# A change to a kernel

A Trainium2 kernel in raw Bass. Each change is traced through the code before it is run; then its result is given, and at the end why.

## The inputs

From the reference program:

~~~python
D_MODEL = 2048
BATCH = 1
SEQ = 256
DEPTH = 1
D_MIX = D_MODEL
D_ATTN = D_MIX // 2
D_SSM = D_MIX - D_ATTN
HEAD_DIM = 64
N_Q_HEADS = D_ATTN // HEAD_DIM
N_KV_HEADS = 2
Q_PER_KV = N_Q_HEADS // N_KV_HEADS
D_KV = N_KV_HEADS * HEAD_DIM
WINDOW = 128
BLOCK = 128
NUM_BUCKETS = 32
MAX_DISTANCE = 128
SSM_GROUP = 16
N_SSM_GROUPS = D_SSM // SSM_GROUP
SSM_STATE = 64
DT_MIN = 0.001
DT_MAX = 0.1
N_EXPERT_GROUPS = 4
EXPERTS_PER_GROUP = 8
TOP_K = 2
D_FF_EXPERT = 512
D_IN_PROJ = D_ATTN + 2 * D_KV + D_SSM
EPS = 1e-6
NEG_INF = -1e30
kernel_name = "hymba_swa_s5_hiermoe_block"
_drawn_inputs = setup_inputs
def setup_inputs(seed: int = 0) -> dict:
    key = jax.random.key(seed)
    ks = jax.random.split(key, 32)
    f32 = jnp.float32
    nrm = lambda k, shape, scale: jax.random.normal(k, shape, f32) * scale
    L = DEPTH
    G, P, HG = N_SSM_GROUPS, SSM_STATE, SSM_GROUP
    NG, E, F = N_EXPERT_GROUPS, EXPERTS_PER_GROUP, D_FF_EXPERT
    lam_im = (jnp.pi * jnp.arange(P, dtype=f32))[None, None, :] + nrm(ks[6], (L, G, P), 0.01)
    log_dt = jax.random.uniform(ks[7], (L, G), f32, math.log(DT_MIN), math.log(DT_MAX))
    return {
        "x": nrm(ks[0], (BATCH, SEQ, D_MODEL), 1.0),
        "rel_bias_table": nrm(ks[1], (NUM_BUCKETS, N_Q_HEADS), 0.5),
        "g_norm_mix": 1.0 + nrm(ks[2], (L, D_MODEL), 0.02),
        "w_in": nrm(ks[3], (L, D_MODEL, D_IN_PROJ), D_MODEL ** -0.5),
        "attn_sinks": nrm(ks[4], (L, N_Q_HEADS), 0.5),
        "lam_re": -0.5 + nrm(ks[5], (L, G, P), 0.01),
        "lam_im": lam_im,
        "log_dt": log_dt,
        "ssm_b_re": nrm(ks[8], (L, G, P, HG), (2.0 * HG) ** -0.5),
        "ssm_b_im": nrm(ks[9], (L, G, P, HG), (2.0 * HG) ** -0.5),
        "ssm_c_re": nrm(ks[10], (L, G, HG, P), (2.0 * P) ** -0.5),
        "ssm_c_im": nrm(ks[11], (L, G, HG, P), (2.0 * P) ** -0.5),
        "ssm_d": nrm(ks[12], (L, G, HG), 1.0),
        "w_glu": nrm(ks[13], (L, D_SSM, D_SSM), D_SSM ** -0.5),
        "b_glu": nrm(ks[14], (L, D_SSM), 0.02),
        "g_attn_out": 1.0 + nrm(ks[15], (L, D_ATTN), 0.02),
        "g_ssm_out": 1.0 + nrm(ks[16], (L, D_SSM), 0.02),
        "w_out": nrm(ks[17], (L, D_MIX, D_MODEL), D_MIX ** -0.5),
        "g_norm_ffn": 1.0 + nrm(ks[18], (L, D_MODEL), 0.02),
        "w_router_group": nrm(ks[19], (L, D_MODEL, NG), D_MODEL ** -0.5),
        "b_router_group": nrm(ks[20], (L, NG), 0.01),
        "w_router_expert": nrm(ks[21], (L, NG, D_MODEL, E), D_MODEL ** -0.5),
        "b_router_expert": nrm(ks[22], (L, NG, E), 0.01),
        "w_gate": nrm(ks[23], (L, NG, E, D_MODEL, F), D_MODEL ** -0.5),
        "w_up": nrm(ks[24], (L, NG, E, D_MODEL, F), D_MODEL ** -0.5),
        "w_down": nrm(ks[25], (L, NG, E, F, D_MODEL), F ** -0.5),
        "g_final": 1.0 + nrm(ks[26], (D_MODEL,), 0.02),
    }
def setup_inputs(seed=0):
    import zlib
    import numpy as np
    out = dict(_drawn_inputs(seed))
    spreads = {}
    factors = {'attn_sinks': 3.529,
     'lam_re': 8.0,
     'b_glu': 6.556,
     'g_attn_out': 4.316,
     'g_ssm_out': 4.005,
     'g_norm_ffn': 3.786,
     'b_router_group': 4.876,
     'b_router_expert': 7.642,
     'g_final': 2.902}
    for name, (base, spread) in spreads.items():
        noise = np.random.default_rng([zlib.crc32(name.encode()), seed]).standard_normal(out[name].shape)
        drawn = base * np.exp(spread * noise) if base else spread * noise
        out[name] = __import__('jax').numpy.asarray(drawn.astype(out[name].dtype))
    for name, factor in factors.items():
        out[name] = (out[name] * factor).astype(out[name].dtype)
    return out
~~~

## The kernel

This version passes the check below. Parts that the changes do not touch are left out, as marked.

~~~python
from contextlib import ExitStack
import concourse.bass as bass
from concourse import mybir
F32 = mybir.dt.float32
I32 = mybir.dt.int32
ALU = mybir.AluOpType
ACT = mybir.ActivationFunctionType
AX = mybir.AxisListType.X
P = 128
D, T, TB = 2048, 256, 2
DC = D // P
NH, HD = 16, 64
W = 128
G, SC, NS = 64, 16, 64
# ... lines 15 to 18 left out
NE, NG, EG, FF = 32, 4, 8, 512
SLOTS = 2 * T
CAP = 64
XMAX = SLOTS // CAP
PADDED = SLOTS + CAP
RING, SLOT = 6, 4096
PRE = 2
N_WIN, N_GLU, N_OUT = 9, 2, 8
NPRE = N_WIN + N_GLU + N_OUT
# ... lines 28 to 38 left out
class Count:
    def __init__(self, sem):
        self.sem, self.n = sem, 0
    def inc(self, ins, by=1):
        self.n += by
        ins.then_inc(self.sem, by)
        return self.n
def hymba_block(nc, a, out):
    with ExitStack() as ctx:
        def sem(name):
            return ctx.enter_context(nc.semaphore(name))
        arena = ctx.enter_context(nc.sbuf_tensor("arena", [P, RING * SLOT + 2 * 9216 + 2 * 4096], F32))
        psum = ctx.enter_context(nc.psum_tensor("psum", [P, 8, 512], F32))
        skew = nc.dram_tensor("bias_skew", [NH, P, 384], F32, kind="Internal")
        def view(start, shape):
            n = 1
            for s in shape:
                n *= s
            v = arena[:, start:start + n]
            if len(shape) > 1:
                names = ["a", "b", "c", "d"][:len(shape)]
                v = v.rearrange(f"p ({' '.join(names)}) -> p {' '.join(names)}",
                                **dict(zip(names[1:], shape[1:])))
            return v
        def small(name, shape, dt=F32):
            return ctx.enter_context(nc.sbuf_tensor(name, [P] + shape, dt))
        ssm_params = ctx.enter_context(nc.sbuf_tensor("ssm_params", [P, 42 * NPAIR], F32))
        at = [0]
# ... lines 67 to 93 left out
        M0 = RING * SLOT
        u4 = view(M0, [NPAIR, NCH])
        BP = (M0 + 2048, BP1)
        bp_r = [view(b, [HP, Q, 2 * SC]) for b in BP]
        bp_i = [view(b + 2048, [HP, Q, 2 * SC]) for b in BP]
        z_r, z_i, tmp_a, tmp_b = ([view(b + 1024 * k, [HP, NCH]) for b in BP] for k in range(4))
        bt_r = view(M0 + 6144, [HP, P])
        bt_i = view(M0 + 8192, [HP, P])
        decay = view(M0 + 6144, [HP, NCH])
        cp_r = view(M0 + 10240, [HP, Q, 2 * SC])
        cp_i = view(M0 + 12288, [HP, Q, 2 * SC])
        toep = view(M0 + 14336, [HP, Q, 2 * SC])
        cos_t = view(M0 + 16384, [HP, NCH])
# ... lines 107 to 113 stand in the diff
        wr = view(M0, [DC, NG + NE])
        R1 = M0 + 18432
        x1 = view(R1, [TB, D])
        uT = view(R1, [8, T])
        qT = view(R1 + 2048, [8, T])
        R2 = R1 + 4096
        hT = view(R2, [DC, T])
# ... lines 121 to 136 stand in the diff
        ssm = view(R2 + 2048, [8, T])
        ssm_rs = view(M0 + 10240, [T])
        y_first = view(M0 + 7168, [4, T])
        ident, ones = small("ident", [P]), small("ones", [P])
        g_mix, g_ffn = small("g_mix", [DC]), small("g_ffn", [DC])
        g_attn, g_ssm = small("g_attn", [8]), small("g_ssm", [8])
        d_skip, b_glu = small("d_skip", [8]), small("b_glu", [8])
        sinks, b_rt = small("sinks", [NH]), small("b_rt", [NG + NE])
# ... lines 145 to 149 left out
        y_rows = ssm_params[:, 0:2 * 512].rearrange("p (b n) -> p b n", b=2)
# ... lines 151 to 153 left out
        landed = [sem(f"ring{k}_landed") for k in range(RING)]
        consumed = sem("ring_consumed")
        x_in, x_again = [sem("x_in0"), sem("x_in1")], sem("x_again")
        small_in, ssm_in, t5_in = sem("small_in"), sem("ssm_in"), sem("t5_in")
        router_in, gfin_in = sem("router_in"), sem("gfin_in")
        const_ready = sem("const_ready")
        pool_self = sem("pool_self")
        dve, act = sem("dve_self"), sem("act_self")
        x_sq = sem("x_sq")
        h_ready = sem("h_ready")
        hT_t, hT_ready = sem("hT_t"), sem("hT_ready")
        proj_out = sem("proj_out")
        table_ready, row_done, row_out, row_dma = sem("table_ready"), sem("row_done"), sem("row_out"), sem("row_dma")
        bias_in = sem("bias_in")
        ssm_mag, ssm_sin = sem("ssm_mag"), sem("ssm_sin")
        dt_ready, ang_ready = sem("dt_ready"), sem("ang_ready")
        u4_ready, u4_act = sem("u4_ready"), sem("u4_act")
        bp_ready, cp_ready = sem("bp_ready"), sem("cp_ready")
        bt_t, bt_out = sem("bt_t"), sem("bt_out")
        toep_zero, toep_mm, toep_out = sem("toep_zero"), sem("toep_mm"), sem("toep_out")
        v_mm, v_read = sem("v_mm"), sem("v_read")
        w_ready, y_mm, y_out = sem("w_ready"), sem("y_mm"), sem("y_out")
        sc_mm, sc_read, sc_ready = sem("sc_mm"), sem("sc_read"), sem("sc_ready")
        probs = sem("probs")
        normed, pt_t, pt_out, pv_mm, pv_out = (sem(n) for n in ("normed", "pt_t", "pt_out", "pv_mm", "pv_out"))
        asq_ready, asq_mm, asq_rt, attn_out = (sem(n) for n in ("asq_ready", "asq_mm", "asq_rt", "attn_out"))
        gelu_in, gelu_out = sem("gelu_in"), sem("gelu_out")
        glu_mm, glu_sig, ssq_ready, ssq_mm, ssq_rt, ssm_out = (sem(n) for n in (
            "glu_mm", "glu_sig", "ssq_ready", "ssq_mm", "ssq_rt", "ssm_out"))
        x1_out, x1_sq, x1_rt, h2_ready = (sem(n) for n in (
# ... lines 184 to 197 stand in the diff
        iota_c = view(keep + 72, [CAP])
        itab = ctx.enter_context(nc.sbuf_tensor("itab", [P, 80], I32))
        base_i, xexp_i, xbase_i, nx_i = itab[:, 0:32], itab[:, 32:40], itab[:, 40:48], itab[:, 48:49]
        rs = lambda o, shape: view(rt + o, shape)
        lg = rs(0, [TB, NG + NE])
        iota_s = view(R2 + 2048, [SLOTS])
        rev_iota = small("rev_iota", [NE])
        iota_e = small("iota_e", [NE])
# ... lines 206 to 216 left out
        both = rs(320, [TB, NE])
        slot_e = rs(384, [TB, NE])
        slot_t = rs(448, [TB, 2])
        big = rs(512, [XMAX, NE])
        big2 = rs(768, [XMAX, NE])
        nxt, xcum = rs(456, [NE]), view(keep + 320, [NE])
        prod4 = rs(320, [TB, EG, NG])
        rowf = view(keep + 296, [3, XMAX])
# ... lines 225 to 247 left out
        def _(sp):
            for b in range(TB):
                sp.dma_start(x1[:, b, :], a["x"][P * b:P * (b + 1), :]).then_inc(x_in[b], 16)
            def room(n):
                if n >= PRE:
                    sp.wait_ge(consumed, n - PRE + 1)
# ... lines 254 to 263 left out
            for k in range(N_OUT):
                room(n)
                cols = slice(256 * k, 256 * (k + 1))
                sp.dma_start(slot3(n % PRE, DC), a["w_out"].rearrange("(c p) n -> p c n", p=P)[:, :, cols]).then_inc(landed[n % PRE], 16)
                n += 1
                if k == 0:
                    sp.wait_ge(gelu_in, 2)
                    sp.wait_ge(sc_mm, 8)
                    for b in range(TB):
                        sp.dma_start(x1[:, b, :], a["x"][P * b:P * (b + 1), :]).then_inc(x_again, 16)
            def fetch(e, block_no, first=False):
                for k in range(RING):
# ... lines 276 to 279 left out
                    elif first:
                        sp.wait_ge(consumed, max(m for m in range(NPRE) if m % PRE == ring_of(k)) + 1)
                    else:
                        sp.wait_ge(consumed, NPRE + RING * (block_no - 1) + k + 1)
# ... lines 284 to 288 left out
            sp.wait_ge(routed, 1)
            nx = sp.value_load(nx_i[0:1, :], min_val=0, max_val=XMAX - 1)
# ... lines 291 to 294 left out
            for b in range(TB):
                sp.wait_ge(fin_ready, b + 1)
                sp.dma_start(out[P * b:P * (b + 1), :], result[:, b, :]).then_inc(stored, 16)
            sp.wait_ge(stored, 16 * TB)
        @block.gpsimd
        def _(pool):
            me = Count(pool_self)
            def link(ins):
                pool.wait_ge(pool_self, me.inc(ins))
            link(pool.memset(ident[:, :], 0.0))
            pool.affine_select(out=ident[:, :], in_=ident[:, :], compare_op=ALU.not_equal, fill=1.0, base=0,
                               pattern=[[-1, P]], channel_multiplier=1).then_inc(const_ready, 1)
            pool.memset(ones[:, :], 1.0).then_inc(const_ready, 1)
            pool.iota(iota_e[:, :], pattern=[[1, NE]], base=0, channel_multiplier=0,
                      allow_small_or_imprecise_dtypes=True).then_inc(const_ready, 1)
            pool.iota(rev_iota[:, :], pattern=[[-1, NE]], base=NE, channel_multiplier=0,
                      allow_small_or_imprecise_dtypes=True).then_inc(const_ready, 1)
# ... lines 312 to 316 left out
            for k in range(4):
                pool.dma_start(bias[:, 4 * k:4 * k + 4, :],
                               bass.AP(tensor=skew, offset=4 * k * P * 384 + P - 1,
# ... lines 320 to 330 left out
                pool.memset(toep[:], 0.0).then_inc(toep_zero, 1)
            pool.wait_ge(consumed, NPRE)
            link(pool.memset(tri[:, :], 1.0))
            pool.affine_select(out=tri[:, :], in_=tri[:, :], compare_op=ALU.is_gt, fill=0.0, base=0,
                               pattern=[[1, P]], channel_multiplier=-1).then_inc(const_ready, 1)
            pool.iota(iota_s[:, :], pattern=[[1, SLOTS]], base=0, channel_multiplier=0,
                      allow_small_or_imprecise_dtypes=True).then_inc(logit, 1)
            pool.iota(iota_c[:, :], pattern=[[1, CAP]], base=0, channel_multiplier=0,
# ... lines 339 to 354 stand in the diff
                window(base)
            nx = pool.value_load(nx_i[0:1, :], min_val=0, max_val=XMAX - 1)
            with pool.If(nx > 0):
                with pool.Fori(0, nx) as j:
                    base = pool.value_load(xbase_i[0:1, bass.ds(j, 1)], min_val=0, max_val=SLOTS)
                    pool.wait_ge(consumed, RING * j + (NPRE + 4 + RING * (NE - 1)))
                    window(base)
        @block.scalar
        def _(sc):
            nc_s = nc.scalar
            me = Count(act)
            def link(ins):
                sc.wait_ge(act, me.inc(ins))
# ... lines 368 to 374 left out
            for g in range(2):
                sc.dma_start(dt[64 * g:64 * g + 64, :], a["log_dt"][g:g + 1, :].partition_broadcast(64)).then_inc(ssm_in, 16)
            for name, tile in (("b_re", braw_r), ("b_im", braw_i), ("c_re", craw_r), ("c_im", craw_i)):
                sc.dma_start(tile[:, :, :], a[name]).then_inc(ssm_in, 16)
            sc.dma_start(sinks[:, :], a["sinks"].partition_broadcast(P)).then_inc(small_in, 16)
            sc.dma_start(b_rt[:, :], a["b_router"].partition_broadcast(P)).then_inc(small_in, 16)
# ... lines 381 to 385 left out
            nc_s.activation(stat[:, 4:6], stat[:, 2:4], ACT.Sqrt).then_inc(x_sq, 1)
            sc.wait_ge(small_in, 16 * 8)
            for c in (c for c in range(DC) if c // 2 % 2 == 0):
                sc.wait_ge(hT_t, c // 2 + 1)
                nc_s.activation(hT[:, c, :], psum[:, c // 2, T * (c % 2):T * (c % 2) + T], ACT.Copy, scale=g_mix[:, c:c + 1]).then_inc(hT_ready, 1)
            sc.wait_ge(row_done, 1)
            nc_s.copy(bias_row[0:NH, :], psum[0:NH, 7, 0:384]).then_inc(row_out, 1)
            sc.wait_ge(ssm_in, 16 * 8)
            nc_s.activation(dt[:, :], dt[:, :], ACT.Exp).then_inc(dt_ready, 1)
            sc.wait_ge(ssm_mag, 1)
            nc_s.activation(mag[:, :], mag[:, :], ACT.Exp).then_inc(ssm_mag, 1)
            sc.wait_ge(ang_ready, 1)
            nc_s.activation(sn[:, :], ang[:, :], ACT.Sin).then_inc(ssm_sin, 1)
            nc_s.activation(cs[:, :], ang[:, :], ACT.Sin, scale=0.5).then_inc(ssm_sin, 1)
            for n in range(4):
                sc.wait_ge(consumed, n + 1)
                nc_s.copy(uT[:, 2 * n:2 * n + 2, :], psum[:, n % 2, :].rearrange("p (a b) -> p a b", a=2)).then_inc(proj_out, 1)
            sc.wait_ge(proj_out, 4)
            for q in range(2, 4):
                for s in range(Q):
                    nc_s.copy(u4v[32 * s:32 * s + 32, q], uTs[32 * q:32 * q + 32, s]).then_inc(u4_act, 1)
            def kv_piece():
                sc.wait_ge(consumed, 5)
# ... lines 409 to 411 left out
                nc_s.copy(vv[:, :, :], psum[:, 0, T:2 * T].rearrange("p (a b) -> p a b", a=2)).then_inc(proj_out, 1)
            def transposed_b(half):
                if half == 1:
                    sc.wait_ge(w_ready, 1)
                for k in range(8):
                    sc.wait_ge(bt_t, 8 * half + k + 1)
                    dst = (bt_r if k % 2 == 0 else bt_i)[:, 4 * (k // 2):4 * (k // 2) + 4, :]
                    nc_s.copy(dst, psum[:, 2 + k % 4, :].rearrange("p (a b) -> p a b", a=4)).then_inc(bt_out, 1)
# ... lines 420 to 428 left out
            def q_pieces(n0, n1):
                for n in range(n0, n1):
                    sc.wait_ge(consumed, n + 1)
                    c = 2 * (n - 5)
                    nc_s.mul(qT[:, c:c + 2, :], psum[:, proj_bank(n), :].rearrange("p (a b) -> p a b", a=2), HD ** -0.5).then_inc(proj_out, 1)
            def ssm_outputs(half):
# ... lines 435 to 438 left out
                for q in range(4):
                    for t in range(Q):
                        dst = y[32 * q:32 * q + 32, :, :].rearrange("p c (t s) -> p s c t", s=Q)[:, t]
                        nc_s.copy(dst, src[32 * t:32 * t + 32, q]).then_inc(y_out, 1)
            def exps(b):
                sc.wait_ge(sc_ready, b + 1)
                s2, m2, a2, e2 = scores[b % 3], mxs[b % 2], sums[b % 2], esink[b % 2]
                for h in range(2):
                    nc_s.activation(s2[:, h, 0:W], s2[:, h, 0:W], ACT.Exp, bias=m2[:, h, 0:1], accum_out=a2[:, h, 0:1]).then_inc(probs, 1)
                    nc_s.activation(s2[:, h, W:3 * W], s2[:, h, W:3 * W], ACT.Exp, bias=m2[:, h, 1:2], accum_out=a2[:, h, 1:2]).then_inc(probs, 1)
                nc_s.activation(e2[:, :, :], e2[:, :, :], ACT.Exp).then_inc(probs, 1)
            def probs_back(b):
                for h in range(2):
                    sc.wait_ge(pt_t, 2 * b + h + 1)
                    nc_s.copy(scores[b % 3][:, h, :], psum[:, 6 + h, 0:3 * W]).then_inc(pt_out, 1)
            def attn_rows(b):
                sc.wait_ge(pv_mm, b + 1)
                nc_s.copy(attnT[:, b, :], psum[:, 1, 0:T]).then_inc(pv_out, 1)
            def gelu(half):
                sc.wait_ge(gelu_in, half + 1)
                ys = ssm[:, 4 * half:4 * half + 4, :]
                nc_s.activation(ys, ys, ACT.Gelu_apprx_tanh).then_inc(gelu_out, 1)
# ... lines 461 to 482 left out
            nc_s.activation(attn_rs[:, :], attn_rs[:, :], ACT.Sqrt).then_inc(asq_rt, 1)
            for c in range(8):
                sc.wait_ge(glu_mm, c + 1)
                nc_s.activation(sgate[:, c, :], psum[:, GLU_BANKS[c % 4], 0:T], ACT.Sigmoid, bias=b_glu[:, c:c + 1]).then_inc(glu_sig, 1)
            sc.wait_ge(ssq_mm, 2)
            nc_s.activation(ssm_rs[:, :], ssm_rs[:, :], ACT.Sqrt).then_inc(ssq_rt, 1)
            sc.wait_ge(ssm_out, 8)
            sc.dma_start(wr[:, :, :], a["w_router"]).then_inc(router_in, 16)
            for k in range(N_OUT):
                sc.wait_ge(x1_out, k + 1)
                for b in range(TB):
                    cols = slice(256 * k, 256 * (k + 1))
                    nc_s.activation(h2[:, b, cols], x1[:, b, cols], ACT.Square, accum_out=tok_sq[:, b, k:k + 1]).then_inc(x1_sq, 1)
            sc.wait_ge(x1_rt, 1)
            nc_s.activation(stat[:, 20:22], stat[:, 18:20], ACT.Sqrt).then_inc(x1_sq, 1)
            for c in (c for c in range(DC) if c // 2 % 2 == 0):
                sc.wait_ge(h2_t, c // 2 + 1)
                nc_s.activation(h2T[:, c, :], psum[:, c // 2, T * (c % 2):T * (c % 2) + T], ACT.Copy, scale=g_ffn[:, c:c + 1]).then_inc(h2_out, 1)
            sc.wait_ge(eexp, 1)
            nc_s.activation(gl_exp[:, :, :], gl_exp[:, :, :], ACT.Exp).then_inc(gexp, 1)
            nc_s.activation(m_diff[:, :, :], m_diff[:, :, :], ACT.Exp).then_inc(gexp, 1)
# ... lines 504 to 509 stand in the diff
                sc.wait_ge(consumed, RING * block_no + (NPRE + 6))
                nc_s.copy(y_rows[:, 0, :], psum[:, 2, :]).then_inc(y_copied, 1)
            with sc.Fori(0, NE) as e:
                expert(e)
            sc.wait_ge(routed, 1)
            nx = sc.value_load(nx_i[0:1, :], min_val=0, max_val=XMAX - 1)
# ... lines 516 to 528 stand in the diff
        @block.vector
        def _(v):
            me = Count(dve)
            nv = nc.vector
            def link(ins):
                v.wait_ge(dve, me.inc(ins))
            TT, TS, STT = nv.tensor_tensor, nv.tensor_scalar, nv.scalar_tensor_tensor
            v.wait_ge(t5_in, 32)
            nv.memset(table[32:33, :], NEG).then_inc(table_ready, 1)
            v.wait_ge(x_sq, 2)
            TS(stat[:, 2:4], stat[:, 0:2], 1.0 / D, EPS, ALU.mult, ALU.add).then_inc(h_ready, 1)
            v.wait_ge(x_sq, 3)
            link(nv.reciprocal(stat[:, 6:8], stat[:, 4:6]))
            for b in range(TB):
                TS(x1[:, b, :], x1[:, b, :], stat[:, 6 + b:7 + b], None, ALU.mult).then_inc(h_ready, 1)
            v.wait_ge(small_in, 16 * 8)
            for c in (c for c in range(DC) if c // 2 % 2 == 1):
                v.wait_ge(hT_t, c // 2 + 1)
                TS(hT[:, c, :], psum[:, c // 2, T * (c % 2):T * (c % 2) + T], g_mix[:, c:c + 1], None, ALU.mult).then_inc(hT_ready, 1)
# ... lines 548 to 550 left out
            link(TS(c1[:, :], ang[:, :], 1.0 / (2 * PI), MAGIC, ALU.mult, ALU.add))
# ... lines 552 to 554 left out
            TS(ang[:, :], ang[:, :], 3.1415925, -3.1415925, ALU.min, ALU.max).then_inc(ang_ready, 1)
# ... lines 556 to 597 left out
            for g in range(2):
                ps, cols = slice(64 * g, 64 * g + 64), slice(SC * g, SC * g + SC)
# ... lines 600 to 608 left out
            def input_matrix(half):
                js = slice(HP * half, HP * half + HP)
                for g in range(2):
                    ps, cols = slice(64 * g, 64 * g + 64), slice(SC * g, SC * g + SC)
# ... lines 613 to 626 left out
            def output_matrix(half, g):
# ... lines 628 to 630 left out
                ps, cols = slice(64 * g, 64 * g + 64), slice(SC * g, SC * g + SC)
# ... lines 632 to 640 left out
                STT(o_i, o_i, -1.0, tmp, ALU.mult, ALU.subtract).then_inc(cp_ready, 1)
# ... lines 642 to 688 left out
            def maxima(b):
# ... lines 690 to 704 left out
                TS(m2[:, :, :], m2[:, :, :], -1.0, None, ALU.mult).then_inc(sc_ready, 1)
            def normalise(b):
# ... lines 707 to 710 left out
                for h in range(2):
                    TS(s2[:, h, 0:W], s2[:, h, 0:W], r2[:, h, 0:1], None, ALU.mult).then_inc(normed, 1)
                    TS(s2[:, h, W:3 * W], s2[:, h, W:3 * W], r2[:, h, 1:2], None, ALU.mult).then_inc(normed, 1)
            def skip(half):
                v.wait_ge(y_out, 16 * (half + 1))
                if half == 0:
                    v.wait_ge(consumed, N_WIN)
# ... lines 718 to 751 left out
            TS(attn_rs[:, :], psum[:, 6, 0:T], 1.0 / (NH * HD), EPS, ALU.mult, ALU.add).then_inc(asq_mm, 1)
            v.wait_ge(asq_rt, 1)
            link(nv.reciprocal(attn_rs[:, :], attn_rs[:, :]))
            for c in range(8):
                STT(mixT[:, c, :], attnT[:, c, :], g_attn[:, c:c + 1], attn_rs[:, :], ALU.mult, ALU.mult).then_inc(attn_out, 1)
# ... lines 757 to 761 left out
            TS(ssm_rs[:, :], psum[:, 7, 0:T], 1.0 / (G * SC), EPS, ALU.mult, ALU.add).then_inc(ssq_mm, 1)
# ... lines 763 to 765 left out
            for c in range(8):
                STT(mixT[:, 8 + c, :], sgate[:, c, :], g_ssm[:, c:c + 1], ssm_rs[:, :], ALU.mult, ALU.mult).then_inc(ssm_out, 1)
            v.wait_ge(x_again, 32)
            for k in range(N_OUT):
                v.wait_ge(consumed, N_WIN + N_GLU + k + 1)
                xs = x1[:, :, 256 * k:256 * (k + 1)]
                TT(xs, psum[:, 2 * (k % 2):2 * (k % 2) + TB, 0:256], xs, ALU.add).then_inc(x1_out, 1)
            v.wait_ge(x1_sq, TB * N_OUT)
            link(nv.tensor_reduce(stat[:, 16:18], tok_sq[:, :, :], AX, ALU.add))
            TS(stat[:, 18:20], stat[:, 16:18], 1.0 / D, EPS, ALU.mult, ALU.add).then_inc(x1_rt, 1)
            v.wait_ge(x1_sq, TB * N_OUT + 1)
            link(nv.reciprocal(stat[:, 22:24], stat[:, 20:22]))
            for b in range(TB):
                TS(h2[:, b, :], x1[:, b, :], stat[:, 22 + b:23 + b], None, ALU.mult).then_inc(h2_ready, 1)
            for c in (c for c in range(DC) if c // 2 % 2 == 1):
                v.wait_ge(h2_t, c // 2 + 1)
                TS(h2T[:, c, :], psum[:, c // 2, T * (c % 2):T * (c % 2) + T], g_ffn[:, c:c + 1], None, ALU.mult).then_inc(h2_out, 1)
            v.wait_ge(router_mm, 1)
            link(TT(lg[:, :, :], psum[:, 0, 0:TB * 36].rearrange("p (b n) -> p b n", b=TB), bcast(b_rt[:, :], 1, TB), ALU.add))
            def first_max(dst, src, m, tmp, n):
# ... lines 786 to 789 left out
                link(nv.tensor_reduce(slot_t[:, :, 0], tmp, AX, ALU.max))
                link(TT(dst, r, bcast(slot_t[:, :, 0], 2, n), ALU.is_equal))
# ... lines 792 to 797 left out
            link(STT(e_sel[:, :, :], k_one[0][:, :, :], NEG, e_sel[:, :, :], ALU.mult, ALU.add))
# ... lines 799 to 801 left out
                link(TT(one32[k].rearrange("p b (g e) -> p b g e", g=NG), bcast(g_one[:, :, :], 3, EG),
                        bcast(k_one[k][:, :, :], 2, NG), ALU.mult))
            TT(both[:, :, :], one32[0][:, :, :], one32[1][:, :, :], ALU.add).then_inc(onehot_ready, 1)
            v.wait_ge(gexp, 2)
            link(nv.tensor_reduce(g_p[:, :, 0], gl_exp[:, :, :], AX, ALU.add))
            link(nv.reciprocal(g_p[:, :, :], g_p[:, :, :]))
            link(TS(w_top[:, :, 0], m_diff[:, :, 0], 1.0, None, ALU.add))
            link(nv.reciprocal(w_top[:, :, 0], w_top[:, :, 0]))
# ... lines 810 to 816 stand in the diff
            link(nv.tensor_copy(base_i[:, :], nxt[:, :]))
            link(TT(slot_e[:, :, :], psum[:, 1, 64:64 + TB * NE].rearrange("p (b e) -> p b e", b=TB), bcast(nxt[:, :], 1, TB), ALU.add))
# ... lines 819 to 824 stand in the diff
                sw = y_tmp[:, :]
                link(TS(sw, sel[:, b, :], w_top[:, b, 0:1], None, ALU.mult))
                link(TT(sel[:, b, :], sel[:, b, :], selw[:, b, :], ALU.add))
                STT(selw[:, b, :], selw[:, b, :], w_top[:, b, 1:2], sw, ALU.mult, ALU.add).then_inc(sel_ready, 1)
            b0 = big[:, 0, :]
            link(TS(xcum[:, :], counts[:, :], float(CAP), None, ALU.is_gt))
            for m in (2, 3):
                link(TS(b0, counts[:, :], float(m * CAP), None, ALU.is_gt))
                link(TT(xcum[:, :], xcum[:, :], b0, ALU.add))
            ends = big[:, 1, :]
            link(nv.tensor_tensor_scan(ends, ones[:, 0:NE], xcum[:, :], 0.0, ALU.mult, ALU.add))
# ... lines 836 to 838 left out
            jrow = bcast(iota_e[:, 0:XMAX], 2, NE)
            link(TT(big[:, :, :], bcast(xcum[:, :], 1, XMAX), jrow, ALU.is_le))
            link(TT(big2[:, :, :], bcast(iota_e2[:, :], 1, XMAX), jrow, ALU.is_gt))
            link(TT(big[:, :, :], big[:, :, :], big2[:, :, :], ALU.mult))
            link(TT(big2[:, :, :], big[:, :, :], bcast(iota_e[:, :], 1, XMAX), ALU.mult))
            link(nv.tensor_reduce(rowf[:, 0, :], big2[:, :, :], AX, ALU.add))
            link(nv.tensor_copy(xexp_i[:, :], rowf[:, 0, :]))
            link(TT(big2[:, :, :], jrow, bcast(xcum[:, :], 1, XMAX), ALU.subtract))
            link(TS(big2[:, :, :], big2[:, :, :], float(CAP), float(CAP), ALU.mult, ALU.add))
            link(TT(big2[:, :, :], big2[:, :, :], big[:, :, :], ALU.mult))
            link(nv.tensor_reduce(rowf[:, 1, :], big2[:, :, :], AX, ALU.add))
            link(TT(big2[:, :, :], big[:, :, :], bcast(counts[:, :], 1, XMAX), ALU.mult))
            link(nv.tensor_reduce(rowf[:, 2, :], big2[:, :, :], AX, ALU.add))
            link(TT(xlim[:, :], rowf[:, 2, :], rowf[:, 1, :], ALU.subtract))
            link(TT(big2[:, :, :], big[:, :, :], bcast(nxt[:, :], 1, XMAX), ALU.mult))
            link(nv.tensor_reduce(rowf[:, 2, :], big2[:, :, :], AX, ALU.add))
            link(TT(rowf[:, 2, :], rowf[:, 2, :], rowf[:, 1, :], ALU.add))
# ... lines 856 to 867 stand in the diff
                v.wait_ge(hidT_mm, block_no + 1)
                v.wait_ge(mask_ready, block_no + 1)
                TT(hid[:, :, :], psum[:, 1, :].rearrange("p (m t) -> p m t", m=4)[:, :, P - CAP:P], bcast(wmask[:, :], 1, 4),
# ... lines 871 to 896 stand in the diff
                v.wait_ge(fin_sq, 2 * b + 2)
                link(nv.reciprocal(stat[:, 30 + b:31 + b], stat[:, 28 + b:29 + b]))
                if b == 0:
                    v.wait_ge(gfin_in, 16)
                STT(result[:, b, :], x1[:, b, :], stat[:, 30 + b:31 + b], g_fin[:, :], ALU.mult, ALU.mult).then_inc(fin_ready, 1)
        @block.tensor
        def _(pe):
            mm, tr = nc.tensor.matmul, nc.tensor.transpose
            pe.wait_ge(table_ready, 1)
            mm(psum[0:NH, 7, 0:384], table[0:33, :], onehot[0:33, :], start=True, stop=True).then_inc(row_done, 1)
            pe.wait_ge(const_ready, 2)
            pe.wait_ge(h_ready, 3)
            hv = x1.rearrange("p b (q c) -> p b c q", c=DC)
            for c in range(DC):
                if c == 14:
                    pe.wait_ge(row_out, 1)
                for b in range(TB):
                    last = tr(psum[:, c // 2, T * (c % 2) + P * b:T * (c % 2) + P * b + P], hv[:, b, c, :], ident[:, :])
# ... lines 915 to 923 left out
            def project(n):
# ... lines 925 to 938 left out
                last.then_inc(consumed, 1)
            pe.wait_ge(hT_ready, DC)
# ... lines 941 to 985 left out
            def attn_scores(b):
# ... lines 987 to 991 left out
                for q0, n0, k0, n in ((0, 0, 0, W), (W, W, 0, 2 * W)):
                    for h in range(2):
                        ps = slice(64 * h, 64 * h + 64)
# ... lines 995 to 1058 left out
            pe.nop().then_inc(consumed, 1)
# ... lines 1060 to 1064 left out
            pe.nop().then_inc(consumed, 1)
# ... lines 1066 to 1077 left out
            for n in range(N_OUT):
# ... lines 1079 to 1087 left out
                last.then_inc(consumed, 1)
            pe.wait_ge(h2_ready, 2)
            hv2 = h2.rearrange("p b (q c) -> p b c q", c=DC)
            for c in range(DC):
                for b in range(TB):
                    last = tr(psum[:, c // 2, T * (c % 2) + P * b:T * (c % 2) + P * b + P], hv2[:, b, c, :], ident[:, :])
                if c % 2:
                    last.then_inc(h2_t, 1)
            pe.wait_ge(h2_out, DC)
            pe.wait_ge(router_in, 16)
            for b in range(TB):
                for k in range(DC):
                    last = mm(psum[:, 0, 36 * b:36 * b + 36], h2T[:, k, P * b:P * b + P], wr[:, k, :],
                              start=(k == 0), stop=(k == DC - 1))
            last.then_inc(router_mm, 1)
            pe.wait_ge(onehot_ready, 1)
            pe.wait_ge(const_ready, 14)
            mm(psum[:, 1, 0:NE], ones[:, :], both[:, 0, :], start=True, stop=False)
            mm(psum[:, 1, 0:NE], ones[:, :], both[:, 1, :], start=False, stop=True)
            mm(psum[:, 1, 64:64 + NE], tri[:, :], both[:, 0, :], start=True, stop=True)
            mm(psum[:, 1, 96:96 + NE], tri[:, :], both[:, 1, :], start=True, stop=False)
            mm(psum[:, 1, 96:96 + NE], ones[:, :], both[:, 0, :], start=False, stop=True).then_inc(count_mm, 1)
# ... lines 1110 to 1119 stand in the diff
                elif c == 4:
                    pe.wait_ge(routed, 1)
                for b in range(TB):
                    last = mm(psum[:, (c + 5) % 8, :], hv2[:, b, c, :], sel[:, b, :], start=(b == 0), stop=(b == TB - 1))
# ... lines 1124 to 1130 stand in the diff
                    pe.wait_ge(landed[ring_of(k)], 16 * block_no + (pre + 16))
                    return ring[ring_of(k)]
                pe.wait_ge(hs_ready, block_no + 1)
                for half, (kg, ku) in enumerate(((GATE_A, UP_A), (GATE_B, UP_B))):
                    wg = weights(kg).rearrange("p (c n) -> p c n", c=8)
                    wu = weights(ku).rearrange("p (c n) -> p c n", c=8)
                    for c in range(8):
                        st, sp_ = half == 0 and c == 0, half == 1 and c == 7
                        g = mm(psum[0:64, 0, :], hs[:, 8 * half + c, :], wg[:, c, :], start=st, stop=sp_)
                        u = mm(psum[64:128, 0, :], hs[:, 8 * half + c, :], wu[:, c, :], start=st, stop=sp_)
                    g.then_inc(consumed, 1)
                    u.then_inc(consumed, 1)
                pe.wait_ge(gated, block_no + 1)
                gv = gated_h[:, :].rearrange("p (q c) -> p c q", c=4)
                for c in range(4):
                    last = tr(psum[:, 1, P * c:P * c + P], gv[:, c, :], ident[:, :])
                last.then_inc(hidT_mm, 1)
                pe.wait_ge(hid_ready, block_no + 1)
                for half, k in enumerate((DOWN_A, DOWN_B)):
                    w = weights(k).rearrange("p (c n) -> p c n", c=2)
                    for c in range(2):
                        for n in range(4):
                            last = mm(psum[64 * (n % 2):64 * (n % 2) + 64, 2 + n // 2, :], hid[:, 2 * half + c, :],
                                      w[:, c, 512 * n:512 * n + 512], start=(half == 0 and c == 0), stop=(half == 1 and c == 1))
# ... lines 1155 to 1164 stand in the diff
            nx = pe.value_load(nx_i[0:1, :], min_val=0, max_val=XMAX - 1)
            with pe.If(nx > 0):
# ... lines 1167 to 1188 stand in the diff
    buckets, half = 32, 16
    oh = np.zeros((buckets + 1, 3 * W), np.float32)
    for m in range(3 * W):
        n = 2 * W - 1 - m
        if not 0 <= n < W:
            oh[buckets, m] = 1.0
        elif n < half:
            oh[n, m] = 1.0
# ... lines 1197 to 1199 left out
def kernel(**inputs):
# ... lines 1201 to 1207 left out
    arrays = {
        "x": x["x"].reshape(T, D), "table": x["rel_bias_table"], "onehot": t5_onehot(),
# ... lines 1210 to 1234 left out
~~~

## The check

Each version is built for the chip and then run in the instruction-level simulator with its race detector on. The run must end, and the outputs must be finite and agree with the reference within bounds. A version can fail by a data race, a semaphore race, a deadlock, NaN or inf, wrong values, a read of memory that it has not written, or a refusal by the build. The simulator fills memory that was never written with NaN and refuses most reads of bytes that still belong to an earlier tile.

## Change 1, to the kernel above

~~~diff
--- before.py
+++ after.py
@@ -107,7 +107,6 @@
         sin_t = view(M0 + 17408, [HP, NCH])
         full_tmp = view(M0 + 10240, [NPAIR, SC])
         h_sorted = view(M0, [DC, PADDED])
-        y_sorted = view(M0 + 9216, [DC, PADDED])
         h2 = view(M0 + 9216, [TB, D])
         h2T = view(M0 + 9216 + 4096, [DC, T])
         rt = M0 + 9216 + 8192
@@ -121,16 +120,20 @@
         mixT = view(R2, [DC, T])
         sel = view(R2, [TB, SLOTS])
         selw = view(R2 + 1024, [TB, SLOTS])
-        selT = view(R2 + 2048, [4, T])
         wrow = view(R2 + 3072, [PADDED])
         keep = R2 + 3072 + PADDED
         hs = view(R2, [DC, CAP])
         gated_h = view(R2 + 1024, [FF])
         hid = view(R2 + 1536, [4, CAP])
         wmask = view(R2 + 1792, [CAP])
-        y_tok = view(0, [4, D])
-        g_fin = view(M0, [D])
-        result = view(M0 + 2048, [TB, D])
+        g_fin = view(M0 + 9216, [D])
+        result = view(M0 + 9216 + 2048, [TB, D])
+        slot_row = view(M0 + 15360, [2, T])
+        place = view(M0 + 15360 + 512, [T])
+        slot_diag = view(M0 + 15360 + 768, [2, TB, P])
+        row_of = view(M0 + 15360 + 1280, [NE])
+        row_of_x = view(M0 + 15360 + 1312, [XMAX])
+        row_in = view(M0 + 15360 + 1320, [1])
         sgate = view(M0 + 4096, [8, T])
         ysq = view(M0 + 6144, [8, T])
         attn_sq = view(M0 + 8192, [8, T])
@@ -184,14 +187,13 @@
             "x1_out", "x1_sq", "x1_rt", "h2_ready"))
         h2_t, h2_out, router_mm = sem("h2_t"), sem("h2_out"), sem("router_mm")
         logit, gexp, eexp = sem("logit"), sem("gexp"), sem("eexp")
-        onehot_ready, count_mm, sel_ready, wrow_mm, selT_t = (sem(n) for n in (
-            "onehot_ready", "count_mm", "sel_ready", "wrow_mm", "selT_t"))
-        gather_act, routed, gather_mm, gather_dve, y_zero = (sem(n) for n in (
-            "gather_act", "routed", "gather_mm", "gather_dve", "y_zero"))
-        mask_ready, silu_ready, gated, hidT_mm, hid_ready, y_copied, y_copied2, yT_mm, y_added, hs_ready = (sem(n) for n in (
-            "mask_ready", "silu_ready", "gated", "hidT_mm", "hid_ready", "y_copied", "y_copied2", "yT_mm", "y_added", "hs_ready"))
-        yt_t, yt_act, yt_dve, comb_mm, comb_out, fin_sq, fin_rt, fin_ready, stored = (sem(n) for n in (
-            "yt_t", "yt_act", "yt_dve", "comb_mm", "comb_out", "fin_sq", "fin_rt", "fin_ready", "stored"))
+        onehot_ready, count_mm, sel_ready, wrow_mm, diag_ready, slots_mm = (sem(n) for n in (
+            "onehot_ready", "count_mm", "sel_ready", "wrow_mm", "diag_ready", "slots_mm"))
+        gather_act, routed, gather_mm, zeroed = (sem(n) for n in ("gather_act", "routed", "gather_mm", "zeroed"))
+        hs_ready, place_ready, mask_ready, silu_ready, gated, hidT_mm, hid_ready = (sem(n) for n in (
+            "hs_ready", "place_ready", "mask_ready", "silu_ready", "gated", "hidT_mm", "hid_ready"))
+        y_copied, y_copied2, comb_mm, summed = (sem(n) for n in ("y_copied", "y_copied2", "comb_mm", "summed"))
+        fin_sq, fin_rt, fin_ready, stored = (sem(n) for n in ("fin_sq", "fin_rt", "fin_ready", "stored"))
         counts = view(keep, [NE])
         base_end = view(keep + 32, [NE])
         xlim = view(keep + 64, [XMAX])
@@ -339,16 +341,20 @@
                       allow_small_or_imprecise_dtypes=True).then_inc(logit, 1)
             pool.memset(wrow[:, SLOTS:PADDED], 0.0).then_inc(logit, 1)
             pool.wait_ge(router_mm, 1)
-            pool.memset(h_sorted[:, :, SLOTS:PADDED], 0.0).then_inc(y_zero, 1)
+            for half in range(2):
+                pool.wait_ge(logit, 3 + half)
+                pool.iota(row_in[64 * half:64 * half + 64, :], pattern=[[0, 1]], base=0, channel_multiplier=1,
+                          allow_small_or_imprecise_dtypes=True).then_inc(logit, 1)
+            pool.wait_ge(logit, 5)
+            pool.memset(h_sorted[:, :, SLOTS:PADDED], 0.0).then_inc(zeroed, 1)
             pool.wait_ge(gather_mm, DC)
             pool.wait_ge(routed, 1)
             pool.wait_ge(gather_act, DC)
-            pool.wait_ge(y_zero, 1)
+            pool.wait_ge(zeroed, 1)
             def window(base):
                 pool.tensor_copy(hs[:, :, :], h_sorted[:, :, bass.ds(base, CAP)]).then_inc(hs_ready, 1)
-            pool.memset(gated_h[0:64, :], 0.0).then_inc(y_zero, 1)
+            pool.memset(gated_h[0:64, :], 0.0).then_inc(zeroed, 1)
             window(pool.value_load(base_i[0:1, 0:1], min_val=0, max_val=SLOTS))
-            pool.memset(y_sorted[:], 0.0).then_inc(y_zero, 1)
             with pool.Fori(1, NE) as e:
                 base = pool.value_load(base_i[0:1, bass.ds(e, 1)], min_val=0, max_val=SLOTS)
                 pool.wait_ge(consumed, RING * e + (NPRE + 4 - RING))
@@ -504,6 +510,8 @@
             for c in range(DC):
                 sc.wait_ge(gather_mm, c + 1)
                 nc_s.activation(h_sorted[:, c, 0:SLOTS], psum[:, (c + 5) % 8, :], ACT.Copy, scale=g_ffn[:, c:c + 1]).then_inc(gather_act, 1)
+            sc.wait_ge(gather_mm, DC)
+            sc.dma_start(g_fin[:, :], a["g_final"].partition_broadcast(P)).then_inc(gfin_in, 16)
             def expert(block_no):
                 sc.wait_ge(consumed, RING * block_no + (NPRE + 4))
                 nc_s.activation(gated_h[64:128, :], psum[0:64, 0, :], ACT.Silu).then_inc(silu_ready, 1)
@@ -516,13 +524,8 @@
             with sc.If(nx > 0):
                 with sc.Fori(0, nx) as j:
                     expert(j + NE)
-            sc.wait_ge(consumed, RING * nx + (NPRE + RING * NE))
-            sc.dma_start(g_fin[:, :], a["g_final"].partition_broadcast(P)).then_inc(gfin_in, 16)
-            for k in range(0, 16, 2):
-                sc.wait_ge(yt_t, k + 1)
-                nc_s.copy(y_tok[:, k // 4, 512 * (k % 4):512 * (k % 4) + 512], psum[:, k % 8, :]).then_inc(yt_act, 1)
             for b in range(TB):
-                sc.wait_ge(comb_out, 4 * (b + 1))
+                sc.wait_ge(summed, 8 * nx + (8 * NE - 4 + 4 * b))
                 nc_s.activation(result[:, b, :], x1[:, b, :], ACT.Square, accum_out=stat[:, 24 + b:25 + b]).then_inc(fin_sq, 1)
                 sc.wait_ge(fin_rt, b + 1)
                 nc_s.activation(stat[:, 28 + b:29 + b], stat[:, 26 + b:27 + b], ACT.Sqrt).then_inc(fin_sq, 1)
@@ -810,7 +813,7 @@
             link(TT(w_top[:, :, 0], w_top[:, :, 0], g_p[:, :, 0], ALU.mult))
             link(TT(w_top[:, :, 1], w_top[:, :, 0], m_diff[:, :, 0], ALU.mult))
             v.wait_ge(count_mm, 1)
-            v.wait_ge(logit, 3)
+            v.wait_ge(logit, 5)
             link(nv.tensor_copy(counts[:, :], psum[:, 1, 0:NE]))
             link(nv.tensor_tensor_scan(base_end[:, :], ones[:, 0:NE], counts[:, :], 0.0, ALU.mult, ALU.add))
             link(TT(nxt[:, :], base_end[:, :], counts[:, :], ALU.subtract))
@@ -819,6 +822,9 @@
             for k in range(2):
                 link(TT(one32[k][:, :, :], one32[k][:, :, :], slot_e[:, :, :], ALU.mult))
                 link(nv.tensor_reduce(slot_t[:, :, k], one32[k][:, :, :], AX, ALU.add))
+            for k in range(2):
+                for b in range(TB):
+                    TS(slot_diag[:, k, b, :], ident[:, :], slot_t[:, b, k:k + 1], None, ALU.mult).then_inc(diag_ready, 1)
             for b in range(TB):
                 link(TS(sel[:, b, :], iota_s[:, :], slot_t[:, b, 0:1], None, ALU.is_equal))
                 link(TS(selw[:, b, :], iota_s[:, :], slot_t[:, b, 1:2], None, ALU.is_equal))
@@ -856,12 +862,17 @@
             link(nv.tensor_copy(xbase_i[:, :], rowf[:, 2, :]))
             v.wait_ge(wrow_mm, 1)
             link(nv.tensor_copy(wrow[:, 0:SLOTS], psum[:, 2, :]))
-            v.wait_ge(selT_t, 1)
-            nv.tensor_copy(selT[:, :, :], psum[:, 3:5, :].rearrange("p b (s t) -> p (b s) t", s=2)).then_inc(routed, 1)
+            link(TS(row_of[:, :], nxt[:, :], row_in[:, :], None, ALU.add))
+            link(TS(row_of_x[:, :], rowf[:, 2, :], row_in[:, :], None, ALU.add))
+            v.wait_ge(slots_mm, 1)
+            nv.tensor_copy(slot_row[:, :, :], psum[:, 3, :].rearrange("p (k t) -> p k t", k=2)).then_inc(routed, 1)
             v.wait_ge(gather_mm, DC)
-            v.wait_ge(y_zero, 3)
+            v.wait_ge(zeroed, 2)
             v.wait_ge(routed, 1)
-            def expert(block_no, base, limit):
+            def expert(block_no, base, limit, row):
+                TS(place[:, :], slot_row[:, 0, :], row, None, ALU.is_equal).then_inc(place_ready, 1)
+                v.wait_ge(place_ready, 2 * block_no + 1)
+                STT(place[:, :], slot_row[:, 1, :], row, place[:, :], ALU.is_equal, ALU.add).then_inc(place_ready, 1)
                 STT(wmask[:, :], iota_c[:, :], limit, wrow[:, bass.ds(base, CAP)], ALU.is_lt, ALU.mult).then_inc(mask_ready, 1)
                 v.wait_ge(silu_ready, block_no + 1)
                 TT(gated_h[64:128, :], psum[64:128, 0, :], gated_h[64:128, :], ALU.mult).then_inc(gated, 1)
@@ -871,26 +882,19 @@
                    ALU.mult).then_inc(hid_ready, 1)
                 v.wait_ge(consumed, RING * block_no + (NPRE + 6))
                 nv.tensor_copy(y_rows[:, 1, :], psum[:, 3, :]).then_inc(y_copied2, 1)
-                for k in range(2):
-                    v.wait_ge(yT_mm, 2 * block_no + (k + 1))
-                    ys = y_sorted[:, 8 * k:8 * k + 8, bass.ds(base, CAP)].rearrange("p (h i) t -> p i h t", h=2)
-                    TT(ys, psum[:, 4 + k, :].rearrange("p (i h t) -> p i h t", i=4, h=2), ys, ALU.add).then_inc(y_added, 1)
+                for b in range(TB):
+                    for n in range(4):
+                        v.wait_ge(comb_mm, 8 * block_no + (4 * b + n + 1))
+                        xs = x1[:, b, 512 * n:512 * n + 512]
+                        TT(xs, psum[:, 4 + n, :], xs, ALU.add).then_inc(summed, 1)
             with v.Fori(0, NE) as e:
                 base = v.value_load(base_i[0:1, bass.ds(e, 1)], min_val=0, max_val=SLOTS)
-                expert(e, base, counts[:, bass.ds(e, 1)])
+                expert(e, base, counts[:, bass.ds(e, 1)], row_of[:, bass.ds(e, 1)])
             nx = v.value_load(nx_i[0:1, :], min_val=0, max_val=XMAX - 1)
             with v.If(nx > 0):
                 with v.Fori(0, nx) as j:
                     base = v.value_load(xbase_i[0:1, bass.ds(j, 1)], min_val=0, max_val=SLOTS)
-                    expert(j + NE, base, xlim[:, bass.ds(j, 1)])
-            for k in range(1, 16, 2):
-                v.wait_ge(yt_t, k + 1)
-                nv.tensor_copy(y_tok[:, k // 4, 512 * (k % 4):512 * (k % 4) + 512], psum[:, k % 8, :]).then_inc(yt_dve, 1)
-            for b in range(TB):
-                for n in range(4):
-                    v.wait_ge(comb_mm, 4 * b + n + 1)
-                    xs = x1[:, b, 512 * n:512 * n + 512]
-                    TT(xs, psum[:, 4 * b + n, :], xs, ALU.add).then_inc(comb_out, 1)
+                    expert(j + NE, base, xlim[:, bass.ds(j, 1)], row_of_x[:, bass.ds(j, 1)])
             for b in range(TB):
                 v.wait_ge(fin_sq, 2 * b + 1)
                 TS(stat[:, 26 + b:27 + b], stat[:, 24 + b:25 + b], 1.0 / D, EPS, ALU.mult, ALU.add).then_inc(fin_rt, 1)
@@ -1110,10 +1114,11 @@
             pe.wait_ge(sel_ready, 2)
             mm(psum[:, 2, :], ones[:, :], selw[:, 0, :], start=True, stop=False)
             mm(psum[:, 2, :], ones[:, :], selw[:, 1, :], start=False, stop=True).then_inc(wrow_mm, 1)
-            for s in range(4):
+            pe.wait_ge(diag_ready, 4)
+            for k in range(2):
                 for b in range(TB):
-                    last = tr(psum[:, 3 + s // 2, T * (s % 2) + P * b:T * (s % 2) + P * b + P], sel[:, b, P * s:P * s + P], ident[:, :])
-            last.then_inc(selT_t, 1)
+                    last = mm(psum[:, 3, T * k + P * b:T * k + P * b + P], ones[:, :], slot_diag[:, k, b, :], start=True, stop=True)
+            last.then_inc(slots_mm, 1)
             for c in range(DC):
                 if c >= 8:
                     pe.wait_ge(gather_act, c - 7)
@@ -1124,7 +1129,7 @@
                 last.then_inc(gather_mm, 1)
             pe.wait_ge(gather_act, DC)
             pe.wait_ge(routed, 1)
-            pe.wait_ge(y_zero, 1)
+            pe.wait_ge(zeroed, 1)
             def expert(block_no, base):
                 def weights(k):
                     pre = 16 * len([m for m in range(NPRE) if m % PRE == ring_of(k)]) if ring_of(k) < PRE else 0
@@ -1155,10 +1160,14 @@
                     last.then_inc(consumed, 1)
                 pe.wait_ge(y_copied, block_no + 1)
                 pe.wait_ge(y_copied2, block_no + 1)
-                for k in range(2):
-                    for i in range(4):
-                        last = tr(psum[:, 4 + k, P * i:P * i + P], y_rows[:, k, P * i:P * i + P], ident[:, :])
-                    last.then_inc(yT_mm, 1)
+                pe.wait_ge(place_ready, 2 * block_no + 2)
+                for b in range(TB):
+                    for n in range(4):
+                        if b > 0:
+                            pe.wait_ge(summed, 8 * block_no + (4 * (b - 1) + n + 1))
+                        ps = slice(64 * (n % 2), 64 * (n % 2) + 64)
+                        mm(psum[:, 4 + n, :], place[ps, P * b:P * b + P], y_rows[ps, n // 2, :],
+                           start=True, stop=True).then_inc(comb_mm, 1)
             with pe.Fori(0, NE) as e:
                 base = pe.value_load(base_i[0:1, bass.ds(e, 1)], min_val=0, max_val=SLOTS)
                 expert(e, base)
@@ -1167,22 +1176,6 @@
                 with pe.Fori(0, nx) as j:
                     base = pe.value_load(xbase_i[0:1, bass.ds(j, 1)], min_val=0, max_val=SLOTS)
                     expert(j + NE, base)
-            pe.wait_ge(y_added, 2 * (nx + NE))
-            for k in range(16):
-                s, n = k // 4, k % 4
-                if k >= 8:
-                    pe.wait_ge(yt_act if k % 2 == 0 else yt_dve, (k - 8) // 2 + 1)
-                for i in range(4):
-                    last = tr(psum[:, k % 8, P * i:P * i + P], y_sorted[:, 4 * n + i, P * s:P * s + P], ident[:, :])
-                last.then_inc(yt_t, 1)
-            pe.wait_ge(yt_act, 8)
-            pe.wait_ge(yt_dve, 8)
-            for b in range(TB):
-                for n in range(4):
-                    for s in range(4):
-                        last = mm(psum[:, 4 * b + n, :], selT[:, s, P * b:P * b + P], y_tok[:, s, 512 * n:512 * n + 512],
-                                  start=(s == 0), stop=(s == 3))
-                    last.then_inc(comb_mm, 1)
 def t5_onehot():
     import math
     import numpy as np
~~~

### Trace

1. Hunks in order.
 - Views: `y_sorted`, `selT`, `y_tok` go. `g_fin` moves to M0+9216 and `result` to M0+11264. New: `slot_row` (512 words), `place` (256), `slot_diag` (512), `row_of` (32), `row_of_x` (8), `row_in` (1), from M0+15360.
 - Semaphores: `diag_ready`, `slots_mm`, `zeroed`, `place_ready`, `summed` replace the transpose, un-sort and combine ones.
 - Pool: two iotas into `row_in`, `logit` up to 5; the `y_sorted` memset goes.
 - Scalar: `g_fin` DMA after the gather; the final square waits on `summed`.
 - Vector: `logit` 5, four `slot_diag` writes, `row_of`, `row_of_x`, the bank 3 copy, `place` per block, and eight adds into `x1` per block.
 - Tensor: four broadcast matmuls into bank 3; per block eight K=64 matmuls into banks 4 to 7; the final un-sort goes.

2. Layout. `h_sorted` takes 16*576 = 9216 words, so it ends at M0+9216. `g_fin` is 9216..11264, `result` 11264..15360, `slot_row` 15360..15872, `place` ..16128, `slot_diag` ..16640, `row_of` ..16672, `row_of_x` ..16680, `row_in` 16680. `rt` starts at 17408. The new views do not meet one another, but they do lie on `h2` (9216..13312) and `h2T` (13312..17408).

3. Is `h2T` dead when the small views are written? Its only printed reader is the router matmul group, which ends in `router_mm`. Pool writes `row_in` after `pool.wait_ge(router_mm, 1)`. Vector writes `slot_diag` after `v.wait_ge(router_mm, 1)`. Both are ordered.

4. Is `h2` dead when the `g_fin` DMA starts? It covers `h2` for b=0, read by the gather through `hv2`. Scalar issues it after `sc.wait_ge(gather_mm, DC)`, the sixteenth gather increment. `result` is first written after every block's b=0 adds, and no printed block reads that range. No clash here.

5. `logit` values. `iota_s` gives 1, `iota_c` 2, `wrow` 3. Pool waits 3, iota gives 4; waits 4, iota gives 5; waits 5. Vector waits 5 before the routing arithmetic, so `row_in` has landed before `row_of` reads it. Pool's chain needs only `router_mm`, so no cycle forms.

6. What does `row_in` hold? Each half is its own iota with base 0 and multiplier 1 over 64 partitions. The data needs p mod 64, since `y_rows` partitions 64..127 hold rows 0..63 of the odd column pieces. This is right if the channel counts from the operand's first partition. The Trainium skill does not say. The split into halves with equal bases has a purpose only under that reading, so a residue of doubt stays.

7. `slot_t` is final after the linked reduces for k=0 and 1. `slot_diag[p,k,b,q]` is identity times `slot_t[p,b,k]`, and ones transposed times that gives `slot_t[q,b,k]` on every partition. The four outputs are 128 columns at T*k+P*b, 512 in all, one bank. Each has start=True; the Trainium skill's PSUM page states that this clears bits and leaves data in place, so the earlier quarters survive. `diag_ready` 4 precedes them and `slots_mm` precedes the copy.

8. Does the gather hit bank 3 early? Gather c uses bank (c+5)%8: 5, 6, 7, 0, then 1 at c=4, 2 at c=5, 3 at c=6. At c=4 stands `pe.wait_ge(routed, 1)`, and `routed` is now incremented by the copy out of bank 3. The wrow copy from bank 2 is linked before that, so all three banks are free.

9. `row_of = nxt + row_in`: `nxt` is at rt+456..488, clear of `big` at 512. `row_of_x` uses `rowf[:, 2, :]`, still the extra bases just copied to `xbase_i`. Both are linked before dynamic column reads.

10. `zeroed`: pad memset gives 1, pool waits 1, the `gated_h[0:64]` memset gives 2. Vector waits 2 before its blocks. Tensor transposes all of `gated_h` after `gated`, which follows vector's wait, so the zeros are visible. The removed third increment has no waiter left.

11. Block 0 values. Vector: `place_ready` 1, self wait for 1, then 2. Tensor waits 2, `y_copied` 1, `y_copied2` 1. For b=0 it writes banks 4, 5, 6, 7, `comb_mm` 1..4. For b=1, n=0 it waits `summed` 1, so bank 4 has been read; n=3 waits 4. Vector waits `comb_mm` 1..8. Counts interlock without a cycle.

12. Block 1, b=0 has no `summed` wait. Can tensor write bank 4 while vector still reads block 0's b=1? Tensor first waits `place_ready` 4, incremented by a vector instruction issued after all eight adds. The Trainium skill gives the VectorE queue as strict FIFO, so those reads are done. The last block, 31, waits `place_ready` 64 and behaves alike; an extra block j uses j+32 in every formula, continuing the counts.

13. `place` overwrite: block 1's first TS follows `v.wait_ge(comb_mm, 8)`, the last matmul reading block 0's `place`. `y_rows` overwrite: its writers wait `consumed` for the new block's down matmuls, which tensor issues after the old combine; matmuls complete in program order. Both are held.

14. `x1` read-after-write on vector: block 1's add to `x1[:, 0, 0:512]` waits `comb_mm` 9, which depends on `place_ready` 4, a later vector completion than the block 0 add. Several vector ops intervene as well, so the same-engine staleness that the Trainium skill's VectorE page warns of does not apply. Within a block the eight slices are disjoint.

15. Arithmetic. Piece n comes from partitions 64*(n%2) of bank 2+n//2, and the combine reads `y_rows[ps, n//2]` into bank 4+n for columns 512n. `place` is [64, 128] stationary, `y_rows` [64, 512] moving, both starting at 0 or 64, and the output is one full bank. The two row tiles never share a bank, since parity of n fixes the tile.

16. Window rows past an expert's count do match the next expert's slots in `place`. Their contribution is zero because `wmask` has `iota_c < limit`, so `hid` and `y_rows` are zero there. Slots from 512 up match no token, and the pad of `h_sorted` is zeroed, so no NaN enters. Overflow rows come through `row_of_x` with `xlim`.

17. Final: total `summed` is 8*(32+nx). Scalar waits 8nx+252 for b=0, when the last block's four b=0 adds are done, and 8nx+256 for b=1. Vector's result STT waits `gfin_in` 16. The old wait on `consumed` guarded only the old `g_fin` place on `h_sorted`.

18. Weighing: no certain fault was found. The riskiest access is the unguarded b=0 rewrite of banks 4 to 7 in the next block, closed by `pe.wait_ge(place_ready, 2 * block_no + 2)`. The remaining doubt is the iota's channel origin on partitions 64..127, which would give wrong values. A pass is forecast.

Verdict before the run: it passes the check (chance of passing: 84 in 100).

### Result

The version passed the check.

## Why change 1 passed

A near version failed with a data race:

~~~text
RaceCondition: Serialization hazard (Pool instruction with Q7 core 4 writing SBUF partitions 64-79 then Pool instruction with Q7 core 0 writing SBUF partitions 64-79): the earlier instruction is Pool instruction #39 and engine Pool is only synchronized with Pool instructions through #35 when the current instruction issues; two Q7 cores both reading, or both writing, the same 16 SBUF partitions at the same time can corrupt data and hang the Pool engine (seen on trn2 hardware). Make the Pool engine wait for the earlier instruction's completion before it issues the current one.
Earlier instruction:
[cut]
~~~

From that version to this one:

~~~diff
--- before.py
+++ after.py
@@ -343,6 +343,8 @@
             pool.wait_ge(router_mm, 1)
             for half in range(2):
+                pool.wait_ge(logit, 3 + half)
                 pool.iota(row_in[64 * half:64 * half + 64, :], pattern=[[0, 1]], base=0, channel_multiplier=1,
                           allow_small_or_imprecise_dtypes=True).then_inc(logit, 1)
+            pool.wait_ge(logit, 5)
             pool.memset(h_sorted[:, :, SLOTS:PADDED], 0.0).then_inc(zeroed, 1)
             pool.wait_ge(gather_mm, DC)
~~~

The riskiest place is the new pair of half-height iotas on Pool. The deciding rule comes from the message and a settled fact: a Pool instruction's Q7 cores are counted from its operand's start partition. In `row_in[64 * half:64 * half + 64, :]` with half = 1, core 0 therefore writes partitions 64-79. In a 128-partition write, core 4 writes them. The GPSIMD page adds that consecutive Pool instructions are no barrier between cores.

The near version lacked `pool.wait_ge(logit, 3 + half)` and `pool.wait_ge(logit, 5)`. Its message has core 4, then core 0, writing 64-79, with Pool synchronised only through #35 and the earlier instruction #39. The text is cut. The later one is likely the half = 1 iota, and the earlier one likely `pool.memset(wrow[:, SLOTS:PADDED], 0.0)`. `pool.wait_ge(router_mm, 1)` does not wait for that memset.

Here `logit` reaches 3 with the `wrow` memset, so the wait for 3 closes that pair. The wait for 4 separates the two iotas, whose partitions are disjoint. The wait for 5 closes the reverse pair, the half = 1 iota (core 0) then the full-height `h_sorted` pad memset (core 4); that wait's removal alone is not run. The interlock on banks 4 to 7 and the sums into `x1` also hold.

The trace in hindsight. The forecast was right, but the core hazard was not seen. Step 5 listed the waits for 3, 4 and 5 and used them only for "`row_in` has landed before `row_of` reads it"; step 18 then named the rewrite of banks 4 to 7 as riskiest. Step 5 is also incomplete in "Pool's chain needs only `router_mm`": the first three `logit` increments also stand behind `pool.wait_ge(consumed, NPRE)`, 19. Tensor makes those 19 increments before it reaches `router_mm`, so no cycle follows. Step 6 rested partly on a guess about the iota's channel origin; the pass supports counting from the operand's first partition in the simulator and shows nothing of the chip. Steps 11 to 13 soundly close the interlock of `comb_mm`, `summed` and `place_ready`.

To carry over. When a change adds a Pool compute instruction whose operand starts above partition 0, count its Q7 cores from that start and check for a completion wait both before it and after it against neighbouring Pool instructions on the same partitions.
